# A change to a kernel

A Trainium2 kernel in raw Bass. Each change is traced through the code before it is run; then its result is given, and at the end why.

## The inputs

From the reference program:

~~~python
D_MODEL = 1024
BATCH = 1
SEQ = 256
DEPTH = 1
DEC_BATCH = 8
DEC_SEQ = 1
PAST_LEN = 1024
PAGE_SIZE = 128
H_A = 8
DH_A = 64
Q_BLOCK = 128
FORGET_BIAS = 7.0
H_B = 4
DK_B = 64
DV_B = 128
GLA_RANK = 16
GLA_TAU = 16.0
GLA_CHUNK = 64
N_EXPERTS = 32
TOP_K = 4
D_FF = 1024
SWIGLU_LIMIT = 7.0
SWIGLU_ALPHA = 1.702
MOE_BLOCK = 128
RMS_EPS = 1e-6
W_A = H_A * DH_A
WK_B = H_B * DK_B
WV_B = H_B * DV_B
IN_SIZES = (W_A, W_A, W_A, H_A, WK_B, WK_B, WV_B, WV_B, GLA_RANK, D_MODEL, D_MODEL)
D_IN = sum(IN_SIZES)
kernel_name = "fox_gla_parallel_moe_adaln_step"
_drawn_inputs = setup_inputs
def setup_inputs(seed: int = 0) -> dict:
    key = jax.random.key(seed)
    ks = jax.random.split(key, 40)
    n_pages = PAST_LEN // PAGE_SIZE
    n_phys = (DEC_BATCH * n_pages * 5) // 4
    f32 = jnp.float32
    def nrm(k, shape, scale):
        return jax.random.normal(k, shape, f32) * scale
    L = DEPTH
    d = D_MODEL
    inputs = {
        "x_prompt": nrm(ks[0], (BATCH, SEQ, d), 1.0),
        "x_sample": nrm(ks[1], (DEC_BATCH, DEC_SEQ, d), 1.0),
        "c_prompt": nrm(ks[2], (BATCH, d), 1.0),
        "c_sample": nrm(ks[3], (DEC_BATCH, d), 1.0),
        "cache_k": nrm(ks[4], (L, n_phys, PAGE_SIZE, H_A, DH_A), 1.0),
        "cache_v": nrm(ks[5], (L, n_phys, PAGE_SIZE, H_A, DH_A), 1.0),
        "cache_logf": jax.nn.log_sigmoid(FORGET_BIAS + nrm(ks[6], (L, n_phys, PAGE_SIZE, H_A), 1.0)),
        "state_gla": nrm(ks[7], (L, DEC_BATCH, H_B, DK_B, DV_B), 0.5),
        "page_table": jax.random.permutation(ks[8], n_phys)[:DEC_BATCH * n_pages]
                          .reshape(DEC_BATCH, n_pages).astype(jnp.int32),
        "g_mix": 1.0 + nrm(ks[9], (L, d), 0.01),
        "g_ffn": 1.0 + nrm(ks[10], (L, d), 0.01),
        "g_final": 1.0 + nrm(ks[11], (d,), 0.01),
        "w_ada": nrm(ks[12], (L, d, 6 * d), 0.5 * d ** -0.5),
        "b_ada": nrm(ks[13], (L, 6 * d), 0.01),
        "w_in": nrm(ks[14], (L, d, D_IN), d ** -0.5),
        "b_f": FORGET_BIAS + nrm(ks[15], (L, H_A), 0.5),
        "w_alpha": nrm(ks[16], (L, GLA_RANK, WK_B), GLA_RANK ** -0.5),
        "b_alpha": nrm(ks[17], (L, WK_B), 0.5),
        "g_gla": 1.0 + nrm(ks[18], (L, WV_B), 0.01),
        "w_branch": nrm(ks[19], (L, W_A + WV_B, d), W_A ** -0.5),
        "w_o": nrm(ks[20], (L, d, d), d ** -0.5),
        "w_router": nrm(ks[21], (L, d, N_EXPERTS), d ** -0.5),
        "b_router": nrm(ks[22], (L, N_EXPERTS), 0.01),
        "w_gu": nrm(ks[23], (L, N_EXPERTS, d, 2 * D_FF), d ** -0.5),
        "b_gu": nrm(ks[24], (L, N_EXPERTS, 2 * D_FF), 0.01),
        "w_d": nrm(ks[25], (L, N_EXPERTS, D_FF, d), D_FF ** -0.5),
        "b_d": nrm(ks[26], (L, N_EXPERTS, d), 0.01),
    }
    return inputs
def setup_inputs(seed=0):
    import zlib
    import numpy as np
    out = dict(_drawn_inputs(seed))
    spreads = {}
    factors = {'cache_k': 6.706,
     'cache_v': 5.467,
     'cache_logf': 200.0,
     'g_mix': 3.969,
     'g_ffn': 13.88,
     'g_final': 187.055,
     'g_gla': 30.05,
     'b_router': 24.821,
     'b_gu': 100.561,
     'b_d': 200.0}
    for name, (base, spread) in spreads.items():
        noise = np.random.default_rng([zlib.crc32(name.encode()), seed]).standard_normal(out[name].shape)
        drawn = base * np.exp(spread * noise) if base else spread * noise
        out[name] = __import__('jax').numpy.asarray(drawn.astype(out[name].dtype))
    for name, factor in factors.items():
        out[name] = (out[name] * factor).astype(out[name].dtype)
    return out
~~~

## The kernel

This version passes the check below. Parts that the changes do not touch are left out, as marked.

~~~python
from contextlib import ExitStack
import concourse.bass as bass
import numpy as np
from concourse import mybir
F32 = mybir.dt.float32
I32 = mybir.dt.int32
U32 = mybir.dt.uint32
ALU = mybir.AluOpType
ACT = mybir.ActivationFunctionType
AX_X = mybir.AxisListType.X
P = 128
D = 1024
KT = D // P
TP = 256
NS = 8
T = TP + NS
# ... lines 17 to 22 left out
NE, TOPK, FF = 32, 4, 1024
CAP = 64
PAIRS = NE // 2
MAX_ROUNDS = -(-T // CAP)
# ... lines 27 to 30 left out
NEG = -1e30
# ... lines 32 to 35 left out
TOK_TILES = [(0, 128), (128, 128), (256, 8)]
# ... lines 37 to 45 left out
VEC_ROWS = {"b_ada": (0, 48), "g_mix": (48, 8), "g_ffn": (56, 8), "g_final": (64, 8), "g_gla": (72, 4),
# ... lines 47 to 49 left out
def decoder_step(nc, x_prompt, x_sample, c_prompt, c_sample, cache_k, cache_v, cache_logf, state_gla,
# ... lines 51 to 54 left out
    with ExitStack() as ctx:
        def sb(name, shape, dt=F32):
            return ctx.enter_context(nc.sbuf_tensor(name, shape, dt))
        def sem(name):
            return ctx.enter_context(nc.semaphore(name))
        ps = ctx.enter_context(nc.psum_tensor("ps", [P, 8, 512], F32))
# ... lines 61 to 63 left out
        before = sb("before", [P, P])
        after = sb("after", [P, P])
# ... lines 66 to 73 left out
        modT = sb("modT", [P, 48, 9])
        cT = sb("cT", [P, KT, 32])
        gain1 = sb("gain1", [P, KT, 9])
        gain2 = sb("gain2", [P, KT, 9])
        xT = sb("xT", [P, KT, T])
        hT = sb("hT", [P, KT, T])
        tok = sb("tok", [P, 3, D])
# ... lines 81 to 98 left out
        ALLP = slice(0, P)
# ... lines 100 to 139 left out
        acc = part(zone, ALLP, 0, KT, T)
        xg = part(zone, ALLP, 2112, KT, 2 * CAP)
        gate_v = part(zone, slice(0, CAP), 3136, FF)
        hid = part(zone, slice(0, CAP), 4160, FF)
        b_d_sb = part(zone, slice(0, NE), 5184, D)
        pick = part(zone, ALLP, 6336, 3, 2 * CAP)
        put = part(zone, ALLP, 6720, 3, 2 * CAP)
        putT = part(zone, ALLP, 7104, T)
        expert_row = part(zone, slice(0, NE), 7368, 2, CAP)
        b_gu_rows = part(zone, slice(0, NE), 7496, 2 * FF)
        place = part(zone, ALLP, 9928, 3, NE)
# ... lines 151 to 156 stand in the diff
        ye_tok = v_tok[:, :, :].rearrange("p a b -> p (a b)")
        at = [0]
        def tiny(rows, *dims):
# ... lines 160 to 162 left out
            return part(small, slice(0, rows), off, *dims)
        ssq = tiny(P, 3)
        rstd = tiny(P, 3)
# ... lines 166 to 179 left out
        o_new = tiny(P, 4, NS)
# ... lines 181 to 183 left out
        logits = part(attn_flat, ALLP, 1024, 3, NE)
        rest = part(attn_flat, ALLP, 1120, 3, NE)
        chosen = part(attn_flat, ALLP, 1216, 3, NE)
        top8 = part(attn_flat, ALLP, 1312, 3, 8)
        keys8 = part(attn_flat, ALLP, 1336, 3, 8)
        b_r = part(attn_flat, ALLP, 1360, NE)
        rounds_f = tiny(P, 2)
        rounds_i = sb("rounds_i", [1, 1], I32)
        row_t = attn_flat[:, 384:384 + T]
# ... lines 193 to 200 left out
        def sig(name):
            if name not in named:
                named[name] = sem("s_" + name)
            return named[name]
        v_index, a_index, q_index = {}, {}, {}
# ... lines 206 to 227 left out
        def load_pages(eng, item, half, done):
# ... lines 229 to 233 left out
            for j, page in zip(order, pages):
                eng.dma_start(ring[:, slot, j * WA:(j + 1) * WA],
                              rows[bass.ds(page, 1), :, :].rearrange("a s c -> (a s) c")).then_inc(done, 16)
        block = ctx.enter_context(nc.Block())
        @block.tensor
        def _(pe):
            def vector_bank():
                n = len(v_index)
                if n >= 3:
                    pe.wait_ge(vector_free, n - 2)
                return ps[:, 2 + n % 3, :]
            def vector_filled(ins, name):
                ins.then_inc(vector_full, 1)
                v_index[name] = len(v_index) + 1
# ... lines 248 to 255 left out
            def from_vector(name):
                pe.wait_ge(vector_free, v_index[name])
            def from_scalar(name):
                pe.wait_ge(scalar_free, a_index[name])
# ... lines 260 to 264 left out
            def transpose(out, in_):
                n = in_.shape[0]
                return pe.transpose(out, in_, ident[0:n, 0:n])
# ... lines 268 to 310 left out
            from_vector("cT")
            pe.wait_ge(sig("rstd_diag"), 1)
            bank = vector_bank()
            for t, (t0, tn) in enumerate(TOK_TILES):
                ins = pe.matmul(bank[:, t0:t0 + tn], ones[0:tn, :], rstd_diag[0:tn, t, 0:tn],
                                start=True, stop=True)
            vector_filled(ins, "rstd")
            modulate(0, vector_bank(), range(4))
            turn_modulation(0)
            def project(item, col, width, name, last=False, free=True):
                w = slot_ap(item)[:, 0:WIN[item][1] * KT].rearrange("p (k c) -> p k c", k=KT)
                c0 = col - WIN[item][0]
# ... lines 323 to 328 stand in the diff
                    vector_filled(ins, name)
                else:
                    scalar_filled(ins, name)
                if last:
                    freed[item] = (scalar_full, len(a_index))
            def query_rows(b):
                if b >= 2:
                    pe.wait_ge(query_free, b - 1)
# ... lines 337 to 343 stand in the diff
            arrived(pe, "ka")
            project("ka", KA, P, "k0")
            bank = vector_bank()
            from_scalar("q3")
            for i in range(4):
                ins = transpose(bank[0:NS, i * P:(i + 1) * P], qT[:, i, TP:T])
            vector_filled(ins, "q_rows")
            for i in range(1, 4):
                project("ka", KA + i * P, P, f"k{i}", last=(i == 3))
            from_vector("q_rows")
# ... lines 354 to 545 left out
            def cached_values(b):
# ... lines 547 to 551 left out
                for j in range(PAGES):
                    row = 32 * (j % 4)
                    ins = pe.matmul(ps[row:row + HA, 5 + b % 2, :], dec_scores[:, b:HA * NS:NS, j], v[:, j, :],
                                    start=(j < 4), stop=(j >= 4), skip_group_check=True)
                release(ins, f"V{b}")
            def sum_values(b):
                pe.wait_ge(sig("masked"), b + 1)
                pe.matmul(ps[0:NS, 7, :], to_row[:, b, :], masked[:, b % 2, :], start=(b == 0),
                          stop=(b == NS - 1)).then_inc(sig("values_summed"), 1)
            for b in range(NS):
# ... lines 562 to 568 stand in the diff
            pe.wait_ge(sig("o_rows"), 1)
            bank = vector_bank()
            for i in range(4):
                ins = transpose(bank[:, i * NS:(i + 1) * NS], o_rows[:, i * P:(i + 1) * P])
            vector_filled(ins, "o_past")
# ... lines 574 to 577 left out
            for m in range(KT):
                for n, src in enumerate((oT[:, :, :], obT)):
                    bank = vector_bank()
# ... lines 581 to 591 left out
            for m in range(KT):
                bank = vector_bank()
                for k in range(KT):
                    ins = pe.matmul(bank[:, 0:T], wo[k // 4][:, k % 4, m * P:(m + 1) * P], hT[:, k, :],
                                    start=(k == 0), stop=(k == KT - 1))
# ... lines 597 to 615 stand in the diff
                    bank = scalar_bank()
# ... lines 617 to 623 stand in the diff
                    pe.matmul(bank[0:tn, t * NE:(t + 1) * NE], ones[:, 0:tn], chosen[:, u, :],
                              start=(u == 0), stop=False)
                pe.matmul(bank[0:tn, t * NE:(t + 1) * NE], before[0:tn, 0:tn], chosen[0:tn, t, :],
                          start=(t == 0), stop=True)
            for t, (t0, tn) in enumerate(TOK_TILES):
# ... lines 629 to 645 stand in the diff
                    out = ps[:, 6 + k // 4, (k % 4) * P:(k % 4 + 1) * P]
                    for t, (t0, tn) in enumerate(TOK_TILES):
                        ins = pe.matmul(out, tok[0:tn, t, k * P:(k + 1) * P], pick[0:tn, t, :],
# ... lines 649 to 655 left out
            def gate_up(n, j, edge, first, between):
# ... lines 657 to 709 left out
            def combine(n, ms):
                for m in ms:
                    if m == 0:
                        pe.wait_ge(sig("ye_ready"), 2 * n + 2)
                    if m >= 2:
                        pe.wait_ge(sig("added"), n * KT + (m - 1))
                    pe.matmul(ps[:, 6 + m % 2, 0:T], ye_tok[:, m * P:(m + 1) * P], putT,
                              start=True, stop=True).then_inc(sig("combined"), 1)
            def pair(n, first, last, cold):
# ... lines 719 to 724 stand in the diff
                    if k == 2:
                        turn_hidden(n, 1, False)
                    if k == 6:
                        turn_put(n)
                gate_up(n, 1, False, cold, beside_b)
# ... lines 730 to 735 stand in the diff
                    gate_up(n + 1, 0, False, False, beside_next_a)
                else:
                    turn_hidden(n, 1, False)
                    turn_put(n)
                down(n, 1, last, False)
            def one_round(rnd):
                n = rnd * PAIRS
                cold = isinstance(rnd, int)
                if not cold:
                    pe.wait_ge(sig("added"), n * KT)
                gather(n)
                gate_up(n, 0, True, cold, lambda k: None)
                pair(n, True, False, cold)
                with pe.Fori(1, PAIRS - 1) as p:
                    pair(n + p, False, False, False)
                pair(n + (PAIRS - 1), False, True, False)
                combine(n + (PAIRS - 1), range(KT))
            pe.wait_ge(sig("b_gu_rows"), 16)
            pe.wait_ge(vector_free, len(v_index))
            pe.wait_ge(scalar_free, len(a_index))
            one_round(0)
            pe.wait_ge(sig("rounds"), 1)
            rounds = pe.value_load(rounds_i[0:1, 0:1], min_val=1, max_val=MAX_ROUNDS)
            with pe.If(rounds > 1):
# ... lines 760 to 768 stand in the diff
                    scalar_filled(ins, f"y_tok{t}{g}")
        @block.scalar
        def _(act):
            def dma(out, in_, name):
                act.dma_start(out, in_).then_inc(sig(name), 16)
            def row(vec, n):
                return vec[0].rearrange("(r p) -> r p", p=P)[0:n, :]
            dma(c_rows[0:1, :], c_prompt, "c_rows")
            dma(c_rows[1:9, :], c_sample, "c_rows")
            vectors = {"b_ada": b_ada, "g_mix": g_mix, "g_ffn": g_ffn, "g_gla": g_gla, "b_alpha": b_alpha}
            for name, (r0, n) in VEC_ROWS.items():
                src = row(vectors[name], n) if name != "g_final" else g_final.rearrange("(r p) -> r p", p=P)
# ... lines 781 to 785 left out
            def take(name):
                act.wait_ge(scalar_full, a_index[name])
                return ps[:, (a_index[name] - 1) % 2, :]
            def copy_out(dst, name, rows=P, cols=T, func=ACT.Copy, scale=1.0):
# ... lines 790 to 793 left out
                nc.scalar.activation(dst, src, func, scale=scale).then_inc(scalar_free, 1)
            def log1p_exp(x, ready, done):
                act.wait_ge(sig(ready), 1)
                nc.scalar.activation(x, x, ACT.Exp).then_inc(sig(ready), 1)
                act.wait_ge(sig(ready), 2)
                nc.scalar.activation(x, x, ACT.Ln, bias=1.0).then_inc(sig(done), 1)
# ... lines 800 to 809 left out
            nc.scalar.activation(rstd, rstd, ACT.Sqrt).then_inc(sig("x_rms"), 1)
# ... lines 811 to 828 left out
            def head_exp(h):
# ... lines 830 to 833 left out
                nc.scalar.activation(sc[:, P:3 * P], sc[:, P:3 * P], ACT.Exp,
                                     bias=row_max[:, 2 * h + 1:2 * h + 2],
# ... lines 836 to 855 left out
            nc.scalar.activation(e_q.rearrange("p a b -> p (a b)"), d, ACT.Exp).then_inc(sig("al_exp"), 1)
            nc.scalar.activation(e_k.rearrange("p a b -> p (a b)"), d, ACT.Exp, scale=-1.0)\
                .then_inc(sig("al_exp"), 1)
            nc.scalar.activation(e_b.rearrange("p a b -> p (a b)"), al_b.rearrange("p a b -> p (a b)"),
                                 ACT.Exp).then_inc(sig("al_exp"), 1)
            act.wait_ge(sig("la_new"), 1)
            nc.scalar.activation(la_new, la_new, ACT.Exp).then_inc(sig("a_new"), 1)
            act.wait_ge(sig("al_rest"), 1)
            nc.scalar.activation(d, d, ACT.Exp).then_inc(sig("rest_exp"), 1)
            for i in range(2):
                copy_out(kd_tok[:, i, :, :].rearrange("p c k -> p (c k)"), f"kd_tok{i}", rows=CH, cols=512)
            gate_names = [f"{item}_{m}" for item in ("ga0", "ga1", "gb0", "gb1") for m in range(4)]
            def take_gates(n):
                for _ in range(n):
# ... lines 870 to 875 left out
            take_gates(2)
            act.wait_ge(sig("dec_shift"), 1)
            nc.scalar.activation(dec_scores[:, :, :], dec_scores[:, :, :], ACT.Exp)
# ... lines 879 to 896 stand in the diff
                    nc.scalar.activation(xg[:, 4 * g:4 * g + 4, :].rearrange("p a b -> p (a b)"),
                                         ps[:, 6 + g, :], ACT.Copy).then_inc(sig("xg_ready"), 1)
            def sigmoid(n, j):
                act.wait_ge(sig("gate_ready"), 2 * n + j + 1)
                nc.scalar.activation(sig_v, gate_v, ACT.Sigmoid, scale=ALPHA).then_inc(sig("sig_ready"), 1)
            def take_hidden(n, j):
                act.wait_ge(sig("turned"), 3 * n + 1 + j)
                nc.scalar.activation(hidT, ps[:, 4, :].rearrange("p (k c) -> p k c", c=CAP), ACT.Copy)\
                    .then_inc(sig("turn_read"), 1)
            def take_put(n):
                act.wait_ge(sig("turned"), 3 * n + 3)
                nc.scalar.activation(putT, ps[:, 4, 0:T], ACT.Copy).then_inc(sig("turn_read"), 1)
            def take_output(n, j, last):
                act.wait_ge(sig("slots_used"), down_done(n, j, last))
# ... lines 911 to 914 left out
            def pair(n, first, last):
                take_hidden(n, 0)
                sigmoid(n, 1)
                if not last:
                    take_gathered(n + 1)
                if not first:
                    act.wait_ge(sig("combined"), n * KT)
                take_output(n, 0, False)
                take_hidden(n, 1)
                take_put(n)
                if not last:
                    sigmoid(n + 1, 0)
                take_output(n, 1, last)
            def one_round(rnd):
                n = rnd * PAIRS
                if not isinstance(rnd, int):
# ... lines 931 to 933 left out
                pair(n, True, False)
                with act.Fori(1, PAIRS - 1) as p:
                    pair(n + p, False, False)
                pair(n + (PAIRS - 1), False, True)
            one_round(0)
            act.wait_ge(sig("rounds"), 1)
            rounds = act.value_load(rounds_i[0:1, 0:1], min_val=1, max_val=MAX_ROUNDS)
            with act.If(rounds > 1):
# ... lines 942 to 954 stand in the diff
            def chain(ins):
                steps[0] += 1
                ins.then_inc(vstep, 1)
                dve.wait_ge(vstep, steps[0])
            def take(name):
                dve.wait_ge(vector_full, v_index[name])
                return ps[:, 2 + (v_index[name] - 1) % 3, :]
            def give(ins, name, then_read=False):
                ins.then_inc(vector_free, 1)
                if then_read:
                    dve.wait_ge(vector_free, v_index[name])
            V = nc.vector
            vec = {name: vecT[:, r0:r0 + n] for name, (r0, n) in VEC_ROWS.items()}
            def across(ap, n):
                return ap.unsqueeze(2).to_broadcast([ap.shape[0], ap.shape[1], n])
# ... lines 970 to 982 left out
            V.tensor_scalar(rstd, ssq, 1.0 / D, EPS, ALU.mult, ALU.add).then_inc(sig("x_var"), 1)
# ... lines 984 to 986 left out
            V.tensor_reduce(head_of_row, ident[:, :].rearrange("p (q h) -> p h q", h=32)[:, 0:HA, :], AX_X, ALU.add)
            for t in range(3):
                ins = V.tensor_scalar(rstd_diag[:, t, :], ident[:, :], rstd[:, t:t + 1], None, ALU.mult)
            ins.then_inc(sig("rstd_diag"), 1)
            def modulation_rows(n):
                give(V.tensor_copy(mod_rows, take(f"mod{n}")), f"mod{n}")
            def modulation(n):
                bank = take(f"modT{n}")
                b = vec["b_ada"][:, 16 * n:16 * n + 16].rearrange("p (q j) -> p q j", j=4)
                give(V.tensor_tensor(modT[:, 16 * n:16 * n + 16, :].rearrange("p (q j) c -> p q j c", j=4),
# ... lines 997 to 1016 stand in the diff
                    dve.wait_ge(query_full, b + 1)
                n = PAGES // 2
                kc = slot_ap(f"K{b}")[:, part_no * n * WA:(part_no + 1) * n * WA]\
                    .rearrange("p (j c) -> p j c", c=WA)
                ins = V.tensor_tensor(kc, kc, ps[:, 5 + b % 2, :].unsqueeze(1).to_broadcast([P, n, WA]), ALU.mult)
# ... lines 1022 to 1031 left out
            dve.wait_ge(scalar_free, a_index["k3"])
# ... lines 1033 to 1041 left out
            give(V.tensor_scalar(fT, take("fa")[0:HA, 0:T], b_f_col[:, 0:1], None, ALU.add), "fa",
                 then_read=True)
# ... lines 1044 to 1067 left out
            def head_mask(h):
                bank = take(f"scores{h}")
                if h >= 2:
                    dve.wait_ge(scalar_full, a_index[f"turned{h - 2}"])
# ... lines 1072 to 1107 left out
            V.tensor_scalar(la_new, al_x[:, :, TP:T], 1.0 / TAU, None, ALU.mult).then_inc(sig("la_new"), 1)
# ... lines 1109 to 1142 left out
            give(V.tensor_copy(past_lf, take("past_lf")[:, :].rearrange("p (a j) -> p a j", j=PAGES)), "past_lf",
                 then_read=True)
# ... lines 1145 to 1171 left out
            V.tensor_copy(mod_rows, ps[:, 7, :]).then_inc(sig("mod1_rows"), 1)
# ... lines 1173 to 1229 left out
            give(V.tensor_reduce(inv, bank[:, :].rearrange("p (a j) -> p a j", j=PAGES), AX_X, ALU.add), "dec_sums",
                 then_read=True)
# ... lines 1232 to 1239 left out
            for b in range(NS):
                dve.wait_ge(*freed[f"V{b}"])
                V.tensor_tensor(masked[:, b % 2, :].rearrange("p (h d) -> p h d", h=HA),
                                ps[:, 5 + b % 2, :].rearrange("p (h d) -> p h d", h=HA),
                                across(head_of_row, DH), ALU.mult).then_inc(sig("masked"), 1)
            dve.wait_ge(sig("values_summed"), NS)
            V.tensor_copy(o_rows, ps[0:NS, 7, :]).then_inc(sig("o_rows"), 1)
            modulation_rows(2)
            o_past = take("o_past")[:, 0:4 * NS].rearrange("p (i b) -> p i b", b=NS)
            give(V.tensor_tensor(o_new, o_new, o_past, ALU.add), "o_past", then_read=True)
            for f in range(2):
                half = slice(64 * f, 64 * f + 64)
                ins = V.tensor_tensor(oT[half, :, TP:T], o_new[half, :, :], inv4[half, :, f, :], ALU.mult)
            ins.then_inc(sig("oT"), 1)
            dve.wait_ge(scalar_free, a_index["gb1_3"])
            for m in range(KT):
                give(V.tensor_tensor(hT[:, m, :], take(f"y0_{m}")[:, 0:T], gaT[:, m, :], ALU.mult), f"y0_{m}")
                give(V.tensor_tensor(gbT[:, m, :], take(f"y1_{m}")[:, 0:T], gbT[:, m, :], ALU.mult), f"y1_{m}",
                     then_read=True)
                ins = V.tensor_tensor(hT[:, m, :], hT[:, m, :], gbT[:, m, :], ALU.add)
# ... lines 1260 to 1319 stand in the diff
                                  ident[0:NE, bass.ds(2 * p + j, 1)].to_broadcast([NE, CAP]))
                    for t, (t0, tn) in enumerate(TOK_TILES):
                        ins = V.tensor_scalar(pick[0:tn, t, j * CAP:(j + 1) * CAP], slots_iota[0:tn, :],
                                              place[0:tn, t, bass.ds(2 * p + j, 1)], None, ALU.is_equal)
                ins.then_inc(sig("pick_ready"), 1)
            def set_put(n, p):
                for j in range(2):
                    for t, (t0, tn) in enumerate(TOK_TILES):
                        ins = V.tensor_scalar(put[0:tn, t, j * CAP:(j + 1) * CAP], slots_iota[0:tn, :],
                                              place[0:tn, t, bass.ds(2 * p + j, 1)],
                                              gates[0:tn, t, bass.ds(2 * p + j, 1)], ALU.is_equal, ALU.mult)
                ins.then_inc(sig("put_ready"), 1)
            def swiglu(n, j, first):
                e = 2 * n + j
                dve.wait_ge(sig("slots_used"), gu_done(n, j, first))
                V.tensor_scalar(gate_v, ps[0:CAP, 2 * j:2 * j + 2, :].rearrange("p a b -> p (a b)"),
                                LIMIT, None, ALU.min).then_inc(sig("gate_ready"), 1)
                V.tensor_scalar(hid, ps[64:64 + CAP, 2 * j:2 * j + 2, :].rearrange("p a b -> p (a b)"),
                                LIMIT, -LIMIT, ALU.min, ALU.max).then_inc(sig("up_clipped"), 1)
                dve.wait_ge(sig("up_clipped"), e + 1)
                V.scalar_tensor_tensor(out=hid, in0=hid, scalar=1.0, in1=gate_v, op0=ALU.add, op1=ALU.mult)\
# ... lines 1341 to 1343 left out
                V.tensor_tensor(hid, hid, sig_v, ALU.mult).then_inc(sig("hid_ready"), 1)
            def add_pair(n):
                for m in range(KT):
# ... lines 1347 to 1354 stand in the diff
                set_put(n, p)
                if not first:
                    add_pair(n - 1)
                swiglu(n, 1, False)
            def one_round(rnd):
                n = rnd * PAIRS
                if not isinstance(rnd, int):
                    for t, (t0, tn) in enumerate(TOK_TILES):
                        ins = V.tensor_scalar(place[0:tn, t, :], place[0:tn, t, :], float(-CAP), None, ALU.add)
# ... lines 1364 to 1392 stand in the diff
                freed[f"K{b}"] = (keys_used, 2 * (b + 1))
            loaded_pages = [False]
            def load(item):
                n = ITEMS.index(item)
                if n >= SLOTS:
                    before_ = ITEMS[n - SLOTS]
                    sp.wait_ge(*freed[before_])
                    if before_ == "state":
                        sp.wait_ge(sig("state_stored"), 16)
                s, _ = landing[item]
# ... lines 1403 to 1415 left out
                elif item[0] in "KV":
                    b = int(item[1:])
                    if not loaded_pages[0]:
                        sp.wait_ge(sig("pages"), 32)
# ... lines 1420 to 1432 left out
            def store(dst, src):
                sp.dma_start(dst, src).then_inc(sig("stored_early"), 16)
            for item in ITEMS:
                load(item)
                if item == "ada0":
# ... lines 1438 to 1441 left out
                    sp.wait_ge(sig("vec_rows"), 16 * len(VEC_ROWS))
                if item == "K2":
                    sp.wait_ge(vector_free, v_index["f_tok"])
# ... lines 1445 to 1452 left out
            def load_expert(kind, e, number, edge, phase_one=False):
                for s in range(4 if kind == "gu" else 2):
                    slot, _ = expert_landing(kind, s, 0, edge)
                    if phase_one and number + s < SLOTS:
                        sp.wait_ge(*freed[ITEMS[len(ITEMS) - SLOTS + number + s]])
                    else:
                        sp.wait_ge(sig("slots_used"), number + (s + 1 - SLOTS))
# ... lines 1460 to 1465 left out
            def load_round(rnd):
                start, phase_one = rnd * (SLOTS * NE), isinstance(rnd, int)
# ... lines 1468 to 1470 left out
                with sp.Fori(1, NE - 1) as e:
                    load_expert("gu", e + 1, start + e * SLOTS + 4, False)
                    load_expert("dn", e, start + e * SLOTS + 8, False)
                load_expert("dn", NE - 1, start + SLOTS * NE - 2, True)
            load_round(0)
            sp.wait_ge(sig("rounds"), 1)
            rounds = sp.value_load(rounds_i[0:1, 0:1], min_val=1, max_val=MAX_ROUNDS)
# ... lines 1478 to 1484 stand in the diff
            nc.gpsimd.memset(ones[:, :], 1.0).then_inc(sig("ones"), 1)
            nc.gpsimd.memset(causal[:, :], 0.0).then_inc(gstep, 1)
            pool.wait_ge(gstep, 2)
            pool.wait_ge(sig("ones"), 1)
            nc.gpsimd.affine_select(out=ident[:, :], in_=ident[:, :], compare_op=ALU.not_equal, fill=1.0,
                                    base=0, pattern=[[-1, P]], channel_multiplier=1).then_inc(sig("ident"), 1)
            nc.gpsimd.affine_select(out=before[:, :], in_=ones[:, :], compare_op=ALU.is_gt, fill=0.0,
                                    base=0, pattern=[[1, P]], channel_multiplier=-1).then_inc(sig("tri"), 1)
            nc.gpsimd.affine_select(out=after[:, :], in_=ones[:, :], compare_op=ALU.is_gt, fill=0.0,
# ... lines 1494 to 1524 left out
            nc.gpsimd.dma_start(w_r, w_router[0].rearrange("(k p) e -> p k e", p=P)).then_inc(sig("w_r"), 16)
            nc.gpsimd.dma_start(b_d_sb, b_d[0]).then_inc(sig("b_d"), 16)
# ... lines 1527 to 1548 left out
~~~

## The check

Each version is built for the chip and then run in the instruction-level simulator with its race detector on. The run must end, and the outputs must be finite and agree with the reference within bounds. A version can fail by a data race, a semaphore race, a deadlock, NaN or inf, wrong values, a read of memory that it has not written, or a refusal by the build. The simulator fills memory that was never written with NaN and refuses most reads of bytes that still belong to an earlier tile.

## Change 1, to the kernel above

~~~diff
--- before.py
+++ after.py
@@ -151,6 +151,7 @@
         gates = part(zone, ALLP, 10024, 3, NE)
         w_r = part(zone, ALLP, 10120, KT, NE)
         gatesT = part(zone, slice(0, NE), 9544, T)
+        logitsT = gatesT
         sq_zone = part(zone, ALLP, 0, KT, T)
         hidT = oT[:, :, :].rearrange("p a b -> p (a b)")[:, 0:KT * CAP].rearrange("p (k c) -> p k c", c=CAP)
         sig_v = k_tok[0:CAP, :, :].rearrange("p a b -> p (a b)")[:, 0:FF]
@@ -323,6 +324,8 @@
                 to_vector = name == "fa"
                 bank = vector_bank() if to_vector else scalar_bank()
                 for k in range(KT):
+                    if name == "q0":
+                        pe.wait_ge(sig("hT"), k + 1)
                     ins = pe.matmul(bank[0:width, 0:T], w[:, k, c0:c0 + width], hT[:, k, :],
                                     start=(k == 0), stop=(k == KT - 1))
                 if to_vector:
@@ -337,7 +340,6 @@
                 ins = pe.matmul(ps[:, 5 + b % 2, :], ident[0:NS, b:b + 1].to_broadcast([NS, P]), q_rows,
                                 start=True, stop=True)
                 ins.then_inc(query_full, 1)
-            pe.wait_ge(sig("hT"), 1)
             arrived(pe, "qa")
             for i in range(4):
                 project("qa", QA + i * P, P, f"q{i}", last=(i == 3))
@@ -562,7 +564,7 @@
                 cached_values(b)
                 if b:
                     sum_values(b - 1)
-                for _ in range({1: 2, 2: 2, 3: 4}.get(b, 0)):
+                for _ in range({1: 2, 2: 2, 3: 2, 4: 1, 5: 1}.get(b, 0)):
                     gate_tile()
             sum_values(NS - 1)
             modulate(8, vector_bank(), range(4))
@@ -597,19 +599,22 @@
                 vector_filled(ins, f"out{m}")
             freed["wo0"] = freed["wo1"] = (vector_full, len(v_index))
             def sum_squares(name, ready):
-                pe.wait_ge(sig(ready), 1)
                 bank = vector_bank()
                 for k in range(KT):
+                    pe.wait_ge(sig(ready), k + 1)
                     ins = pe.matmul(bank[:, 0:T], ones[:, :], sq_zone[:, k, :], start=(k == 0), stop=(k == KT - 1))
                 vector_filled(ins, name)
             sum_squares("x1_ss", "x1_sq")
-            pe.wait_ge(sig("h2T"), 1)
             pe.wait_ge(sig("w_r"), 16)
             bank = vector_bank()
+            for k in range(KT):
+                pe.wait_ge(sig("h2T"), k + 1)
+                ins = pe.matmul(bank[0:NE, 0:T], w_r[:, k, :], hT[:, k, :], start=(k == 0), stop=(k == KT - 1))
+            vector_filled(ins, "logitsT")
+            from_vector("logitsT")
+            bank = vector_bank()
             for t, (t0, tn) in enumerate(TOK_TILES):
-                for k in range(KT):
-                    ins = pe.matmul(bank[0:tn, t * NE:(t + 1) * NE], hT[:, k, t0:t0 + tn], w_r[:, k, :],
-                                    start=(k == 0), stop=(k == KT - 1))
+                ins = transpose(bank[0:tn, t * NE:(t + 1) * NE], logitsT[:, t0:t0 + tn])
             vector_filled(ins, "logits")
             for t, (t0, tn) in enumerate(TOK_TILES):
                 for g in range(2):
@@ -617,7 +622,7 @@
                     for k in range(4):
                         ins = transpose(bank[0:tn, k * P:(k + 1) * P], hT[:, 4 * g + k, t0:t0 + tn])
                     scalar_filled(ins, f"h2_tok{t}{g}")
-            pe.wait_ge(sig("chosen"), 3)
+            pe.wait_ge(sig("chosen"), 1)
             bank = vector_bank()
             for t, (t0, tn) in enumerate(TOK_TILES):
                 for u in range(t):
@@ -629,17 +634,18 @@
                 ins = pe.matmul(bank[:, 3 * NE:4 * NE], ones[0:tn, :], chosen[0:tn, t, :],
                                 start=(t == 0), stop=(t == 2))
             vector_filled(ins, "places")
-            pe.wait_ge(sig("gates"), 3)
-            bank = vector_bank()
-            for t, (t0, tn) in enumerate(TOK_TILES):
-                ins = transpose(bank[0:NE, t0:t0 + tn], gates[0:tn, t, :])
-            vector_filled(ins, "gatesT")
-            from_vector("gatesT")
-            pe.wait_ge(sig("b_d"), 16)
-            for m in range(KT):
-                bank = vector_bank()
-                vector_filled(pe.matmul(bank[:, 0:T], b_d_sb[:, m * P:(m + 1) * P], gatesT, start=True, stop=True),
-                              f"bias{m}")
+            def output_bias():
+                pe.wait_ge(sig("gates"), 1)
+                for t, (t0, tn) in enumerate(TOK_TILES):
+                    ins = transpose(ps[0:NE, 5, t0:t0 + tn], gates[0:tn, t, :])
+                ins.then_inc(sig("gates_turned"), 1)
+                pe.wait_ge(sig("b_d"), 16)
+                pe.wait_ge(sig("gatesT"), 1)
+                for m in range(KT):
+                    if m >= 2:
+                        pe.wait_ge(sig("bias_read"), m - 1)
+                    pe.matmul(ps[:, 6 + m % 2, 0:T], b_d_sb[:, m * P:(m + 1) * P], gatesT,
+                              start=True, stop=True).then_inc(sig("biased"), 1)
             def gather(n):
                 pe.wait_ge(sig("pick_ready"), n + 1)
                 for k in range(KT):
@@ -719,6 +725,8 @@
                 def beside_b(k):
                     if not first:
                         combine(n - 1, (k, k + 1))
+                    if cold and k == 0:
+                        output_bias()
                     if k == 4:
                         turn_hidden(n, 0, cold)
                 def beside_next_a(k):
@@ -730,6 +738,8 @@
                 if not last:
                     if not first:
                         pe.wait_ge(sig("added"), n * KT)
+                    if cold:
+                        pe.wait_ge(sig("bias_read"), KT)
                     gather(n + 1)
                 down(n, 0, False, cold)
                 if not last:
@@ -760,9 +770,9 @@
                 with pe.Fori(1, rounds) as rnd:
                     one_round(rnd)
             sum_squares("x2_ss", "x2_sq")
-            pe.wait_ge(sig("yT"), 1)
-            for t, (t0, tn) in enumerate(TOK_TILES):
-                for g in range(2):
+            for g in range(2):
+                pe.wait_ge(sig("yT"), 4 * g + 4)
+                for t, (t0, tn) in enumerate(TOK_TILES):
                     bank = scalar_bank()
                     for k in range(4):
                         ins = transpose(bank[0:tn, k * P:(k + 1) * P], hT[:, 4 * g + k, t0:t0 + tn])
@@ -879,18 +889,17 @@
             nc.scalar.activation(s_new, s_new, ACT.Exp).then_inc(sig("dec_probs"), 1)
             take_gates(8)
             def squares_and_root(x_ready, sq_ready, sums, rms_ready):
-                act.wait_ge(sig(x_ready), 1)
-                nc.scalar.activation(sq_zone, xT[:, :, :], ACT.Square).then_inc(sig(sq_ready), 1)
+                for k in range(KT):
+                    act.wait_ge(sig(x_ready), k + 1)
+                    nc.scalar.activation(sq_zone[:, k, :], xT[:, k, :], ACT.Square).then_inc(sig(sq_ready), 1)
                 act.wait_ge(vector_free, v_index[sums])
                 nc.scalar.activation(row_t, row_t, ACT.Sqrt).then_inc(sig(rms_ready), 1)
             squares_and_root("x1", "x1_sq", "x1_ss", "x1_rms")
             for t, (t0, tn) in enumerate(TOK_TILES):
                 for g in range(2):
                     copy_out(tok[0:tn, t, g * 512:(g + 1) * 512], f"h2_tok{t}{g}", rows=tn, cols=512)
-            for t, (t0, tn) in enumerate(TOK_TILES):
-                act.wait_ge(sig("top_neg"), t + 1)
-                nc.scalar.activation(logits[0:tn, t, :], logits[0:tn, t, :], ACT.Exp,
-                                     bias=keys8[0:tn, t, 7:8]).then_inc(sig("top_exp"), 1)
+            act.wait_ge(sig("top_shift"), 1)
+            nc.scalar.activation(logits, logits, ACT.Exp).then_inc(sig("top_exp"), 1)
             def take_gathered(n):
                 for g in range(2):
                     act.wait_ge(sig("gathered"), 2 * n + g + 1)
@@ -942,13 +951,9 @@
                 with act.Fori(1, rounds) as rnd:
                     one_round(rnd)
             squares_and_root("x2", "x2_sq", "x2_ss", "x2_rms")
-            for t, (t0, tn) in enumerate(TOK_TILES):
-                for g in range(2):
+            for g in range(2):
+                for t, (t0, tn) in enumerate(TOK_TILES):
                     copy_out(tok[0:tn, t, g * 512:(g + 1) * 512], f"y_tok{t}{g}", rows=tn, cols=512)
-            act.wait_ge(scalar_free, len(a_index))
-            act.dma_start(y_prompt[0].rearrange("(t p) d -> p t d", p=P), tok[:, 0:2, :]).then_inc(sig("stored"), 16)
-            act.dma_start(y_sample.rearrange("b s d -> (b s) d"), tok[0:NS, 2, :]).then_inc(sig("stored"), 16)
-            act.wait_ge(sig("stored"), 32)
         @block.vector
         def _(dve):
             steps = [0]
@@ -997,20 +1002,26 @@
                                      bank.rearrange("p (j q c) -> p q j c", j=4, q=4)[:, :, :, 0:9],
                                      b.unsqueeze(3).to_broadcast([P, 4, 4, 9]), ALU.add),
                      f"modT{n}", then_read=True)
-            def normed(gain, shift, g, scale):
+            def normed(gain, shift, g, scale, done):
                 V.scalar_tensor_tensor(out=gain[:, :, :], in0=modT[:, scale:scale + KT, :], scalar=1.0,
                                        in1=across(vec[g], 9), op0=ALU.add, op1=ALU.mult)
-                chain(V.tensor_tensor(hT[:, :, :], xT[:, :, :], row_t.unsqueeze(1).to_broadcast([P, KT, T]),
-                                      ALU.mult))
-                for k in range(KT):
-                    V.tensor_scalar(hT[:, k, 0:TP], hT[:, k, 0:TP], gain[:, k, 0:1],
-                                    modT[:, shift + k, 0:1], ALU.mult, ALU.add)
+                chain(V.tensor_tensor(hT[:, :, TP:T], xT[:, :, TP:T],
+                                      row_t[:, TP:T].unsqueeze(1).to_broadcast([P, KT, NS]), ALU.mult))
                 chain(V.tensor_tensor(hT[:, :, TP:T], hT[:, :, TP:T], gain[:, :, 1:9], ALU.mult))
-                return V.tensor_tensor(hT[:, :, TP:T], hT[:, :, TP:T], modT[:, shift:shift + KT, 1:9], ALU.add)
+                V.tensor_tensor(hT[:, :, TP:T], hT[:, :, TP:T], modT[:, shift:shift + KT, 1:9], ALU.add)
+                for k in range(KT + 1):
+                    if k < KT:
+                        V.scalar_tensor_tensor(out=hT[:, k, 0:TP], in0=xT[:, k, 0:TP], scalar=gain[:, k, 0:1],
+                                               in1=row_t[:, 0:TP], op0=ALU.mult, op1=ALU.mult)\
+                            .then_inc(sig(done + "_scaled"), 1)
+                    if k:
+                        dve.wait_ge(sig(done + "_scaled"), k)
+                        V.tensor_scalar(hT[:, k - 1, 0:TP], hT[:, k - 1, 0:TP], modT[:, shift + k - 1, 0:1], None,
+                                        ALU.add).then_inc(sig(done), 1)
             give(V.tensor_copy(row_t, take("rstd")[:, 0:T]), "rstd", then_read=True)
             modulation_rows(0)
             modulation(0)
-            normed(gain1, 0, "g_mix", KT).then_inc(sig("hT"), 1)
+            normed(gain1, 0, "g_mix", KT, "hT")
             def keys_half(b, part_no):
                 if part_no == 0:
                     arrived(dve, f"K{b}")
@@ -1260,60 +1271,48 @@
                 if m == 0:
                     modulation(2)
             ins.then_inc(sig("mixed"), 1)
-            def residual(m, branch, gate, done, sample_tmp):
-                V.tensor_tensor(sample_tmp, branch[:, TP:T], modT[:, gate + m, 1:9], ALU.mult)
-                done(V.scalar_tensor_tensor(out=xT[:, m, 0:TP], in0=branch[:, 0:TP], scalar=modT[:, gate + m, 0:1],
-                                            in1=xT[:, m, 0:TP], op0=ALU.mult, op1=ALU.add))
-                return V.tensor_tensor(xT[:, m, TP:T], xT[:, m, TP:T], sample_tmp, ALU.add)
             for m in range(KT):
-                ins = residual(m, take(f"out{m}")[:, 0:T], 16,
-                               lambda i, m=m: give(i, f"out{m}", then_read=True), o_new[:, m % 4, :])
-            ins.then_inc(sig("x1"), 1)
+                branch, gate, tmp = take(f"out{m}")[:, 0:T], 16 + m, o_new[:, m % 4, :]
+                V.tensor_tensor(tmp, branch[:, TP:T], modT[:, gate, 1:9], ALU.mult)
+                give(V.scalar_tensor_tensor(out=xT[:, m, 0:TP], in0=branch[:, 0:TP], scalar=modT[:, gate, 0:1],
+                                            in1=xT[:, m, 0:TP], op0=ALU.mult, op1=ALU.add), f"out{m}",
+                     then_read=True)
+                V.tensor_tensor(xT[:, m, TP:T], xT[:, m, TP:T], tmp, ALU.add).then_inc(sig("x1"), 1)
             def rms_row(name, rms_ready):
                 give(V.tensor_scalar(row_t, take(name)[:, 0:T], 1.0 / D, EPS, ALU.mult, ALU.add), name,
                      then_read=True)
                 dve.wait_ge(sig(rms_ready), 1)
                 chain(V.reciprocal(row_t, row_t))
             rms_row("x1_ss", "x1_rms")
-            normed(gain2, 24, "g_ffn", 32).then_inc(sig("h2T"), 1)
+            normed(gain2, 24, "g_ffn", 32, "h2T")
+            give(V.tensor_copy(logitsT, take("logitsT")[0:NE, 0:T]), "logitsT")
+            chain(V.memset(logits, 0.0))
             bank = take("logits")
             dve.wait_ge(sig("b_r"), 16)
             for t, (t0, tn) in enumerate(TOK_TILES):
                 ins = V.tensor_tensor(logits[0:tn, t, :], bank[0:tn, t * NE:(t + 1) * NE], b_r[0:tn, :], ALU.add)
             give(ins, "logits", then_read=True)
-            for t, (t0, tn) in enumerate(TOK_TILES):
-                lg = logits[0:tn, t, :]
-                chain(V.max(out=top8[0:tn, t, :], in_=lg))
-                V.tensor_copy(keys8[0:tn, t, 0:4], top8[0:tn, t, 0:4])
-                chain(V.tensor_copy(keys8[0:tn, t, 4:8], top8[0:tn, t, 0:1].to_broadcast([tn, 4])))
-                chain(V.match_replace(out=rest[0:tn, t, :], in_to_replace=keys8[0:tn, t, :], in_values=lg,
-                                      imm_value=NEG))
-                V.tensor_tensor(chosen[0:tn, t, :], rest[0:tn, t, :], lg, ALU.not_equal)\
-                    .then_inc(sig("chosen"), 1)
-                V.tensor_scalar(keys8[0:tn, t, 7:8], top8[0:tn, t, 0:1], -1.0, None, ALU.mult)\
-                    .then_inc(sig("top_neg"), 1)
-            for t, (t0, tn) in enumerate(TOK_TILES):
-                dve.wait_ge(sig("top_exp"), t + 1)
-                g = gates[0:tn, t, :]
-                chain(V.tensor_tensor(g, logits[0:tn, t, :], chosen[0:tn, t, :], ALU.mult))
-                chain(V.tensor_reduce(rstd[0:tn, t:t + 1], g, AX_X, ALU.add))
-                chain(V.reciprocal(rstd[0:tn, t:t + 1], rstd[0:tn, t:t + 1]))
-                V.tensor_scalar(g, g, rstd[0:tn, t:t + 1], None, ALU.mult).then_inc(sig("gates"), 1)
+            for t in range(3):
+                ins = V.max(out=top8[:, t, :], in_=logits[:, t, :])
+            chain(ins)
+            V.tensor_copy(keys8[:, :, 0:4], top8[:, :, 0:4])
+            chain(V.tensor_copy(keys8[:, :, 4:8], top8[:, :, 0:1].to_broadcast([P, 3, 4])))
+            for t in range(3):
+                ins = V.match_replace(out=rest[:, t, :], in_to_replace=keys8[:, t, :], in_values=logits[:, t, :],
+                                      imm_value=NEG)
+            chain(ins)
+            V.tensor_tensor(chosen, rest, logits, ALU.not_equal).then_inc(sig("chosen"), 1)
+            V.tensor_tensor(logits, logits, top8[:, :, 0:1].to_broadcast([P, 3, NE]), ALU.subtract)\
+                .then_inc(sig("top_shift"), 1)
             bank = take("places")
+            dve.wait_ge(sig("chosen"), 1)
+            chain(V.memset(place, 0.0))
             chain(V.tensor_reduce(rounds_f[:, 0:1], bank[:, 3 * NE:4 * NE], AX_X, ALU.max))
             for t, (t0, tn) in enumerate(TOK_TILES):
                 ins = V.scalar_tensor_tensor(out=place[0:tn, t, :], in0=bank[0:tn, t * NE:(t + 1) * NE], scalar=1.0,
                                              in1=chosen[0:tn, t, :], op0=ALU.add, op1=ALU.mult)
             give(ins, "places", then_read=True)
-            for t, (t0, tn) in enumerate(TOK_TILES):
-                ins = V.tensor_scalar(place[0:tn, t, :], place[0:tn, t, :], -1.0, None, ALU.add)
-            chain(ins)
-            thresholds = rest[:, 0, 0:MAX_ROUNDS - 1]
-            for r in range(1, MAX_ROUNDS):
-                ins = V.tensor_scalar(thresholds[:, r - 1:r], rounds_f[:, 0:1], float(CAP * r), None, ALU.is_gt)
-            chain(ins)
-            chain(V.tensor_reduce(rounds_f[:, 1:2], thresholds, AX_X, ALU.add))
-            V.tensor_scalar(rounds_i[0:1, 0:1], rounds_f[0:1, 1:2], 1.0, None, ALU.add).then_inc(sig("rounds"), 1)
+            chain(V.tensor_scalar(place, place, -1.0, None, ALU.add))
             def set_pick(n, p):
                 for j in range(2):
                     V.tensor_copy(expert_row[:, j, :],
@@ -1347,8 +1346,10 @@
                     dve.wait_ge(sig("combined"), n * KT + m + 1)
                     V.tensor_tensor(acc[:, m, :], acc[:, m, :], ps[:, 6 + m % 2, 0:T], ALU.add)\
                         .then_inc(sig("added"), 1)
-            def pair(n, p, first, last):
+            def pair(n, p, first, last, cold=False):
                 swiglu(n, 0, first)
+                if cold:
+                    output_bias()
                 if not last:
                     dve.wait_ge(sig("slots_used"), n * 12 + 5)
                     set_pick(n + 1, p + 1)
@@ -1364,29 +1365,48 @@
                     ins.then_inc(sig("moved_up"), 1)
                     dve.wait_ge(sig("moved_up"), rnd)
                 set_pick(n, 0)
-                pair(n, 0, True, False)
+                if isinstance(rnd, int):
+                    rounds_and_gates()
+                pair(n, 0, True, False, cold=isinstance(rnd, int))
                 with dve.Fori(1, PAIRS - 1) as p:
                     pair(n + p, p, False, False)
                 pair(n + (PAIRS - 1), PAIRS - 1, False, True)
                 add_pair(n + (PAIRS - 1))
-            give(V.tensor_copy(gatesT, take("gatesT")[0:NE, 0:T]), "gatesT")
-            for m in range(KT):
-                give(V.tensor_copy(acc[:, m, :], take(f"bias{m}")[:, 0:T]), f"bias{m}", then_read=(m == KT - 1))
+                dve.wait_ge(sig("added"), n * KT + PAIRS * KT)
+            def rounds_and_gates():
+                thresholds = rest[:, 0, 0:MAX_ROUNDS - 1]
+                for r in range(1, MAX_ROUNDS):
+                    ins = V.tensor_scalar(thresholds[:, r - 1:r], rounds_f[:, 0:1], float(CAP * r), None, ALU.is_gt)
+                chain(ins)
+                chain(V.tensor_reduce(rounds_f[:, 1:2], thresholds, AX_X, ALU.add))
+                V.tensor_scalar(rounds_i[0:1, 0:1], rounds_f[0:1, 1:2], 1.0, None, ALU.add).then_inc(sig("rounds"), 1)
+                dve.wait_ge(sig("top_exp"), 1)
+                chain(V.tensor_tensor(gates, logits, chosen, ALU.mult))
+                chain(V.tensor_reduce(rstd, gates, AX_X, ALU.add))
+                chain(V.reciprocal(rstd, rstd))
+                V.tensor_tensor(gates, gates, across(rstd, NE), ALU.mult).then_inc(sig("gates"), 1)
+            def output_bias():
+                dve.wait_ge(sig("gates_turned"), 1)
+                V.tensor_copy(gatesT, ps[0:NE, 5, 0:T]).then_inc(sig("gatesT"), 1)
+                for m in range(KT):
+                    dve.wait_ge(sig("biased"), m + 1)
+                    V.tensor_copy(acc[:, m, :], ps[:, 6 + m % 2, 0:T]).then_inc(sig("bias_read"), 1)
+                dve.wait_ge(sig("bias_read"), KT)
             one_round(0)
             dve.wait_ge(sig("rounds"), 1)
             rounds = dve.value_load(rounds_i[0:1, 0:1], min_val=1, max_val=MAX_ROUNDS)
             with dve.If(rounds > 1):
                 with dve.Fori(1, rounds) as rnd:
                     one_round(rnd)
-            dve.wait_ge(sig("added"), PAIRS * KT)
+            chain(V.tensor_tensor(acc[:, :, TP:T], acc[:, :, TP:T], modT[:, 40:40 + KT, 1:9], ALU.mult))
+            chain(V.tensor_tensor(xT[:, :, TP:T], xT[:, :, TP:T], acc[:, :, TP:T], ALU.add))
             for m in range(KT):
-                ins = residual(m, acc[:, m, :], 40, chain, o_new[:, m % 4, :])
-            ins.then_inc(sig("x2"), 1)
+                V.scalar_tensor_tensor(out=xT[:, m, 0:TP], in0=acc[:, m, 0:TP], scalar=modT[:, 40 + m, 0:1],
+                                       in1=xT[:, m, 0:TP], op0=ALU.mult, op1=ALU.add).then_inc(sig("x2"), 1)
             rms_row("x2_ss", "x2_rms")
-            chain(V.tensor_tensor(hT[:, :, :], xT[:, :, :], row_t.unsqueeze(1).to_broadcast([P, KT, T]), ALU.mult))
             for k in range(KT):
-                ins = V.tensor_scalar(hT[:, k, :], hT[:, k, :], vec["g_final"][:, k:k + 1], None, ALU.mult)
-            ins.then_inc(sig("yT"), 1)
+                V.scalar_tensor_tensor(out=hT[:, k, :], in0=xT[:, k, :], scalar=vec["g_final"][:, k:k + 1],
+                                       in1=row_t, op0=ALU.mult, op1=ALU.mult).then_inc(sig("yT"), 1)
         @block.sync
         def _(sp):
             for b in range(NS):
@@ -1478,7 +1498,16 @@
             with sp.If(rounds > 1):
                 with sp.Fori(1, rounds) as rnd:
                     load_round(rnd)
+            for g in range(2):
+                cols = slice(g * 512, (g + 1) * 512)
+                sp.wait_ge(scalar_free, a_index[f"y_tok1{g}"])
+                sp.dma_start(y_prompt[0].rearrange("(t p) d -> p t d", p=P)[:, :, cols], tok[:, 0:2, cols])\
+                    .then_inc(sig("stored"), 16)
+                sp.wait_ge(scalar_free, a_index[f"y_tok2{g}"])
+                sp.dma_start(y_sample.rearrange("b s d -> (b s) d")[:, cols], tok[0:NS, 2, cols])\
+                    .then_inc(sig("stored"), 16)
             sp.wait_ge(sig("stored_early"), 16 * 6)
+            sp.wait_ge(sig("stored"), 64)
         @block.gpsimd
         def _(pool):
             nc.gpsimd.memset(ident[:, :], 0.0).then_inc(gstep, 1)
~~~

### Trace

1. Hunks in order.
 - `logitsT = gatesT`: zone words 9544 to 9808, partitions 0 to 31.
 - `project`: per-k waits on `hT`; the single wait before "qa" goes.
 - Gate tiles in the value loop: 2,2,4 becomes 2,2,2,1,1.
 - `sum_squares`: per-k waits. Router: computed as [32, 264], then turned.
 - `chosen`: 3 becomes 1. Bias: moved to `output_bias`, banks 5, 6, 7, with `gates_turned`, `gatesT`, `biased`, `bias_read`.
 - Pair 0: calls it, and waits on `bias_read` before `gather(1)`. Final transposes: g outermost, `yT` 4 and 8.
 - ScalarE: Square per k, one Exp on `logits`, stores removed.
 - VectorE: `normed`, residual, top-k on 128 rows, `rounds_and_gates`, bias, tail.
 - SP: four stores, `stored` 64.

2. Is each `hT` slice complete when its count arrives? The sample columns go first: `chain` on x*row, `chain` on the gain product, then the shift. `gain` is written before the first chain, so that wait covers it. The loop at k=0 issues scale 0. At k=1 it issues scale 1, waits `_scaled` 1 and adds to slice 0. At k=4 it issues scale 4, waits 4 and adds to slice 3. At k=8 it waits 8 and adds to slice 7. The count of `hT` is then 8. VectorE is a strict FIFO, so the sample shift precedes the first count. TensorE waits 1 to 8 in "q0"; the later "q1" and "ka" follow the wait for 8. The x1 version uses its own names, `h2T` and `h2T_scaled`.

3. Gate tiles: 2+2+2+1+1 = 8, the old total, matching `take_gates(8)`. ScalarE takes them in the same order after `dec_probs`. The last item now frees after V5 rather than V3. Could SP need that slot before V4 or V5 arrives? `sp.wait_ge(*freed[before_])` looks SLOTS items back, with SLOTS 6 by the 4 + 2 pieces per expert. A cycle needs gb1 at least six items before V5. The order of `ITEMS` is left out, so this stays an unclosed risk.

4. Square per k in phase x1: ScalarE waits `x1` k+1. The sample add carries that count and follows the prompt STT and its `vector_free` wait. `tmp` is written before that STT, so the same wait covers the read. ScalarE writes `sq_zone[:, k, :]` while TensorE still forms out1 to out7 from `wo` and `hT`. Neither is `sq_zone` by the printed names; the layout of the earlier zone views is left out.

5. Square in phase x2: `sq_zone` is exactly `acc`. Does ScalarE overwrite `acc` still being read? Count k+1 comes from the STT that reads `acc[:, k, 0:TP]`, and the sample columns of `acc` were read in two chained operations before. Slice k is therefore dead. TensorE waits `x2_sq` k+1 for slice k. The removed `added` wait is replaced by `dve.wait_ge(sig("added"), n * KT + PAIRS * KT)`, 128 in round 0 and 256 in round 1.

6. Router: `w_r[:, k, :]` is [128, 32] and `hT[:, k, :]` is [128, 264], giving [32, 264] in one bank (1056 bytes). VectorE copies to `logitsT`; `from_vector("logitsT")` orders the turn. Each transpose takes [32, tn] with `ident[0:32, 0:32]` into [tn, 32]. Words 9544 to 9808 start where `b_gu_rows` ends (7496 + 2048) and stop before `place` at 9928. `gatesT` overwrites them later, after the logits bank was taken.

7. Top-k on full rows: does tile 2 read unwritten rows 8 to 127? `chain(V.memset(logits, 0.0))` fills them. There top8 is 0, eight zeros are replaced, `chosen` holds eight ones, the exponential is 1 and the sum is 8, so the reciprocal is finite. TensorE reads only `chosen[0:tn]` for tile 2, and `chosen[:, u, :]` only for u of 0 and 1. For real rows the repeated top value has no second match unless values tie, as before. `place` is zeroed under a chain, multiplied, and turned to -1 for the spare rows.

8. The subtract overwrites `logits` right behind the `not_equal` that reads it. This is write after read on one engine with no wait between the two, but the subtract itself reads the same `logits` view that it overwrites in place, so it likely passes. The inputs `rest`, `logits` and `top8` have all been waited for. `chosen` is waited on before `place` uses it, and `top_shift` orders Exp.

9. Counts: `chosen` 1, `gates` 1, `top_exp` 1 each have one producer and waits of 1. `rounds` is raised before pair 0 on VectorE; TensorE, ScalarE, VectorE and SP wait on it after round 0. `gates` feeds `set_put` as a scalar: in between, `output_bias` waits `gates_turned`, which TensorE raises only after `gates` 1.

10. Can `output_bias` deadlock? TensorE: gather(0), gate_up(0,0), then within gate_up(0,1) at k=0 the turn into bank 5. VectorE: set_pick, gates, swiglu(0,0), which needs only gate_up(0,0) and the first sigmoid, then its half. TensorE waits `gatesT` 1; m=0 and m=1 go free, m=2 waits `bias_read` 1, m=7 waits 6. VectorE waits `biased` 1 to 8. Nothing in either half needs slot 5; the `n * 12 + 5` wait comes after. No cycle.

11. Banks 6 and 7: gather(0) is read by `take_gathered`, and gate_up needs the resulting `xg`; its wait is left out. Bank m%2 is rewritten only after the read two steps earlier. gather(1) waits `bias_read` 8. Bank 5 was last used by the masked values, read before. Where `down` writes is left out, but it follows this step, after the VectorE copy. `acc` reuses x1's `sq_zone`, whose sum was taken. Its final `bias_read` wait closes the read in `add_pair`.

12. Vector bank numbering loses gatesT and eight biases on both sides and gains logitsT on both. The entry wait on `len(v_index)` is met by "places".

13. Tail: `yT` 4 covers slices 0 to 3, 8 the rest. Both engines now loop g outermost, so `a_index` agrees. SP waits for y_tok1g, which implies y_tok0g, then y_tok2g. Columns 0 to 511 leave while ScalarE writes 512 to 1023: disjoint bytes. Four DMAs give 64, waited in full.

14. Waits on `hT`, `h2T`, `x1` or `x2` in unprinted lines would now be met early; none is visible. The riskiest new access is Square over `acc`, closed by the `x2` count on the STT. The main open risk is the slot cycle of step 3. No fault follows from the printed lines, so the forecast is a pass.

Verdict before the run: it passes the check (chance of passing: 77 in 100).

### Result

The version passed the check.

## Why change 1 passed

A near version failed with a semaphore race:

~~~text
SemaphoreRace: Activation (I-6998) waits for semaphore $208 s_stored >= 32, which can be met by SP (I-6498) (incremented it to 16), SP (I-6500) (incremented it to 32) and also by SP (I-6502) (incremented it to 48), SP (I-6504) (incremented it to 64): on hardware the wait may pass after either.
~~~

From that version to this one:

~~~diff
--- before.py
+++ after.py
@@ -565,5 +565,5 @@
                 if b:
                     sum_values(b - 1)
-                for _ in range({1: 2, 2: 2, 3: 4}.get(b, 0)):
+                for _ in range({1: 2, 2: 2, 3: 2, 4: 1, 5: 1}.get(b, 0)):
                     gate_tile()
             sum_values(NS - 1)
@@ -955,5 +955,4 @@
                 for t, (t0, tn) in enumerate(TOK_TILES):
                     copy_out(tok[0:tn, t, g * 512:(g + 1) * 512], f"y_tok{t}{g}", rows=tn, cols=512)
-            act.wait_ge(sig("stored"), 32)
         @block.vector
         def _(dve):
@@ -1348,6 +1347,8 @@
                     V.tensor_tensor(acc[:, m, :], acc[:, m, :], ps[:, 6 + m % 2, 0:T], ALU.add)\
                         .then_inc(sig("added"), 1)
-            def pair(n, p, first, last):
+            def pair(n, p, first, last, cold=False):
                 swiglu(n, 0, first)
+                if cold:
+                    output_bias()
                 if not last:
                     dve.wait_ge(sig("slots_used"), n * 12 + 5)
@@ -1366,11 +1367,12 @@
                 set_pick(n, 0)
                 if isinstance(rnd, int):
-                    first_bias()
-                pair(n, 0, True, False)
+                    rounds_and_gates()
+                pair(n, 0, True, False, cold=isinstance(rnd, int))
                 with dve.Fori(1, PAIRS - 1) as p:
                     pair(n + p, p, False, False)
                 pair(n + (PAIRS - 1), PAIRS - 1, False, True)
                 add_pair(n + (PAIRS - 1))
-            def first_bias():
+                dve.wait_ge(sig("added"), n * KT + PAIRS * KT)
+            def rounds_and_gates():
                 thresholds = rest[:, 0, 0:MAX_ROUNDS - 1]
                 for r in range(1, MAX_ROUNDS):
@@ -1384,4 +1386,5 @@
                 chain(V.reciprocal(rstd, rstd))
                 V.tensor_tensor(gates, gates, across(rstd, NE), ALU.mult).then_inc(sig("gates"), 1)
+            def output_bias():
                 dve.wait_ge(sig("gates_turned"), 1)
                 V.tensor_copy(gatesT, ps[0:NE, 5, 0:T]).then_inc(sig("gatesT"), 1)
@@ -1396,5 +1399,4 @@
                 with dve.Fori(1, rounds) as rnd:
                     one_round(rnd)
-            dve.wait_ge(sig("added"), PAIRS * KT)
             chain(V.tensor_tensor(acc[:, :, TP:T], acc[:, :, TP:T], modT[:, 40:40 + KT, 1:9], ALU.mult))
             chain(V.tensor_tensor(xT[:, :, TP:T], xT[:, :, TP:T], acc[:, :, TP:T], ALU.add))
~~~

The output stores are the place where the near version broke. The kernel before the change issued two stores from ScalarE, and ScalarE waited for `stored` at 32, the total of those two.

The change moves them to SP and makes them four, each adding 16, for a total of 64. The near version kept `act.wait_ge(sig("stored"), 32)` beside them. Its message names exactly that wait: it can be met by SP's increments to 16 and 32, and also by those to 48 and 64. Several DMAs in flight finish in no fixed order, so a count of 32 does not say which stores landed.

This version has no such wait on ScalarE. The printed wait on `stored` is SP's final `sp.wait_ge(sig("stored"), 64)`, the sum of all four increments, which only one state can meet. The deciding rule is behind the message: among DMA increments on one semaphore, as here, one that a wait does not count must be ordered after the wait or after the increments that the wait counts. The Trainium skill's DMA page adds that in-flight DMAs sharing a semaphore can fill each other's partial counts, and that only the full count means landed.

The source reads are ordered by `sp.wait_ge(scalar_free, a_index[f"y_tok1{g}"])` and its `y_tok2` twin, one pair for each column half. The removed ScalarE wait alone accounts for the message; the other differences were not run separately.

On a chip. No chip run of this version is shown, and a pass in the simulator leaves that open.

The trace in hindsight. The forecast was right. Step 13 decided it: "Four DMAs give 64, waited in full." Recounted, 4 x 16 = 64. It did not list who else waits on `stored`, nor name the removed ScalarE wait at 32, so the hazard the near version shows was closed only in effect. Step 3 left the slot cycle open because `ITEMS` is not printed; the run ended, which settles that doubt for the simulator. Steps 4, 11 and 14 also touched left-out lines: the earlier zone views, gate_up's wait, where `down` writes, and unseen waits on `hT`, `h2T`, `x1` or `x2`. The result shows no failure from them in the simulator.

To carry over. When DMA stores move to another queue and are split, recount the semaphore's total and find every wait on it on every engine. A wait left at the old partial total can be met by different stores, unless the uncounted increments are ordered after the wait or after the counted ones.
